# A change to a kernel

A Trainium2 kernel in Tile. Each change is traced through the code before it is run; then its result is given, and at the end why.

## The inputs

From the reference program:

~~~python
D_MODEL = 1024
BATCH = 1
SEQ = 512
DEPTH = 1
DILATED_GROUPS = ((128, 1), (512, 4), (2048, 16))
N_ATT_GROUPS = 3
ATT_HEADS_PER_GROUP = 4
ATT_HEAD_DIM = 128
ATT_WIDTH = N_ATT_GROUPS * ATT_HEADS_PER_GROUP * ATT_HEAD_DIM
ATT_OUT_WIDTH = ATT_HEADS_PER_GROUP * ATT_HEAD_DIM
ATT_Q_BLOCK = 128
ROPE_THETA = 500000.0
ROPE_DIMS = ATT_HEAD_DIM // 4
MLSTM_HEADS = 4
MLSTM_WIDTH = D_MODEL
MLSTM_HEAD_DIM = MLSTM_WIDTH // MLSTM_HEADS
MLSTM_CHUNK = 64
CONV_WIDTH = 4
D_FF = ((8 * D_MODEL // 3 + 127) // 128) * 128
RMS_EPS = 1e-6
COL_SIZES = (ATT_WIDTH, ATT_WIDTH, ATT_WIDTH, 2 * MLSTM_WIDTH, MLSTM_WIDTH, MLSTM_WIDTH,
             MLSTM_HEADS, MLSTM_HEADS, D_MODEL, D_MODEL)
IN_WIDTH = 3 * ATT_WIDTH + 4 * MLSTM_WIDTH + 2 * MLSTM_HEADS + 2 * D_MODEL
DEPTH_2 = 2
N_MIXERS = 2
N_HEADS = 16
HEAD_DIM = 64
N_KV_HEADS = 4
GROUP = N_HEADS // N_KV_HEADS
IDX_HEADS = 8
IDX_DIM = 64
TOPK_MAX = 256
Q_BLOCK = 128
ROPE_THETA_2 = 10000.0
CONV_WIDTH_2 = 3
def setup_inputs(seed=0):
    out = dict(first_inputs(seed))
    for name, value in second_inputs(seed + 1).items():
        if name != "x":
            out[name + "_2"] = value
    return out
def setup_inputs(seed=0):
    import zlib
    import numpy as np
    out = dict(_drawn_inputs(seed))
    spreads = {}
    factors = {'conv_b': 8.0,
     'mlstm_i_bias': 64.0,
     'ffn2_post_g': 3.201,
     'norm1_g_2': 6.359,
     'norm2_g_2': 8.0,
     'attn_q_norm_g_2': 8.0,
     'attn_k_norm_g_2': 8.0,
     'idx_k_ln_g_2': 8.0,
     'idx_k_ln_b_2': 8.0}
    for name, (base, spread) in spreads.items():
        noise = np.random.default_rng([zlib.crc32(name.encode()), seed]).standard_normal(out[name].shape)
        drawn = base * np.exp(spread * noise) if base else spread * noise
        out[name] = __import__('jax').numpy.asarray(drawn.astype(out[name].dtype))
    for name, factor in factors.items():
        out[name] = (out[name] * factor).astype(out[name].dtype)
    return out
~~~

## The kernel

This version passes the check below. Parts that the changes do not touch are left out, as marked.

~~~python
import math
from contextlib import ExitStack
import numpy as np
import concourse.bass as bass
import concourse.tile as tile
from concourse import mybir
from concourse._compat import with_exitstack
F32 = mybir.dt.float32
F32R = mybir.dt.float32r
BF = mybir.dt.bfloat16
I32 = mybir.dt.int32
AF = mybir.ActivationFunctionType
ALU = mybir.AluOpType
AX = mybir.AxisListType
P = 128
S = 512
D = 1024
ND = D // P
NT = S // P
DFF = 2816
EPS = 1e-6
NEG = -1e30
STAGES = ("ffn1", "mix", "ffn2", "dsa", "ffn3", "conv", "ffn4")
MIX_COLS = {}
# ... lines 25 to 29 left out
DSA_COLS = {"q": 0, "k": 1024, "v": 1280, "qi": 1536, "ki": 2048, "wi": 2112}
C_ID, C_INV, C_PERM, C_ZSEL, C_EXP, C_MASK, C_ROPC, C_ROPS, C_END = (
    0, 128, 130, 258, 458, 714, 1866, 2378, 2890)
C_KEEP = C_PERM
# ... lines 34 to 60 left out
class Weights:
    NRAW, NHL = 3, 4
    def __init__(self, nc, raw_pool, hl_pool, plan):
        self.nc, self.rp, self.hp = nc, raw_pool, hl_pool
        self.units = []
        self.chunks = []
        for key, src, kt, cols, subs in plan:
            self.chunks.append((src, kt, cols, len(self.units) + len(subs)))
            for s in subs:
                self.units.append((key, len(self.chunks) - 1, s))
        self.raw = {}
        self.parts = {}
        self.n_load = self.n_split = self.n_take = self.n_done = 0
        self.pool_lo = False
    def _load(self):
        src, kt, cols, _ = self.chunks[self.n_load]
        t = self.rp.tile([P, kt, cols], F32, tag="raw", name=f"raw{self.n_load}")
        self.nc.sync.dma_start(t, src)
        self.raw[self.n_load] = t
        self.n_load += 1
    def _loads(self):
        whole = 0
        if self.n_split < len(self.units):
            whole = self.units[self.n_split][1]
        else:
            whole = len(self.chunks)
        while self.n_load < min(len(self.chunks), whole + self.NRAW):
            self._load()
    def pump(self, most=None):
# ... lines 90 to 93 left out
        while self.n_split < limit:
# ... lines 95 to 98 left out
            hi = self.hp.tile(shape, F32R, tag="whi", name=f"whi{self.n_split}")
            lo = self.hp.tile(shape, F32R, tag="wlo", name=f"wlo{self.n_split}")
# ... lines 101 to 106 left out
    def take(self, key):
        if self.n_split <= self.n_take:
            self.pump()
        assert self.units[self.n_take][0] == key, (self.units[self.n_take][0], key)
        got = self.parts.pop(self.n_take)
        self.n_take += 1
        return got
    def done(self, n=1):
        self.n_done += n
        self.pump()
def chunk_T(key, w, k0, kt, c0, cols):
    src = w[k0 * P:(k0 + kt) * P, c0:c0 + cols].rearrange("(k p) c -> p k c", p=P)
    subs = [(0, kt, c, min(c + P, cols)) for c in range(0, cols, P)]
    return (key, src, kt, cols, subs)
def chunk_N(key, w, k0, kt, c0, cols):
    src = w[k0 * P:(k0 + kt) * P, c0:c0 + cols].rearrange("(k p) c -> p k c", p=P)
    subs = [(k, k + 2, 0, cols) for k in range(0, kt, 2)]
    return (key, src, kt, cols, subs)
HALVES = ((0, 12), (12, 10))
def plan_ffn(n, wg, wu, wd):
    plan = []
    for t0, nt in HALVES:
        for c in range(t0, t0 + nt, 2):
            plan.append(chunk_T(n, wg, 0, ND, c * P, 256))
            plan.append(chunk_T(n, wu, 0, ND, c * P, 256))
        for c in range(0, D, 256):
            plan.append(chunk_T(n, wd, t0, nt // 2, c, 256))
            plan.append(chunk_T(n, wd, t0 + nt // 2, nt // 2, c, 256))
    return plan
def plan_mix(A):
    w = A["w_in"][0]
    C = MIX_COLS
    plan = []
    for g in range(3):
        plan += [chunk_N("mix", w, k, 4, C["v"] + 512 * g, 512) for k in (0, 4)]
    for hh in range(4):
        for n in ("q", "k"):
            plan += [chunk_T("mix", w, 0, ND, C[n] + 512 * g + P * hh, P) for g in range(3)]
    def qk(n):
        return [chunk_T("mix", w, 0, ND, C["qk"] + o + 256 * n, 256) for o in (0, 1024)]
    plan += [chunk_T("mix", w, 0, ND, C["ga"] + 256 * n, 256) for n in range(4)]
    plan += qk(0)
    for g in range(2):
        plan += [chunk_N("mix", w, k, 4, C["vm"] + 512 * g, 512) for k in (0, 4)]
    for n in range(1, 4):
        plan += qk(n)
    plan += [chunk_T("mix", A["w_att_branch"][0], 0, 4, P * d, 256) for d in range(0, ND, 2)]
    for n in range(4):
        plan.append(chunk_T("mix", w, 0, ND, C["om"] + 256 * n, 256))
    for d in range(0, ND, 2):
        plan.append(chunk_T("mix", w, 0, ND, C["gm"] + P * d, 256))
        plan.append(chunk_T("mix", A["w_mlstm_branch"][0], 0, ND, P * d, 256))
    for d in range(0, ND, 2):
        plan.append(chunk_T("mix", A["w_out"][0], 0, ND, P * d, 256))
    return plan
def plan_dsa(A):
    w = A["attn_w_in_2"][0]
    C = DSA_COLS
    plan = [chunk_T("dsa", w, 0, ND, C["qi"] + 256 * c, 256) for c in range(2)]
    plan.append(chunk_T("dsa", w, 0, ND, C["ki"], 72))
    plan += [chunk_T("dsa", w, 0, ND, C["k"], 256), chunk_T("dsa", w, 0, ND, C["v"], 256)]
    plan += [chunk_T("dsa", w, 0, ND, C["q"] + 256 * c, 256) for c in range(4)]
    plan += [chunk_T("dsa", A["attn_w_out_2"][0], 0, ND, 256 * c, 256) for c in range(4)]
    return plan
def plan_conv(A):
    w = A["conv_w_in_2"][0]
    plan = []
    for d in range(0, ND, 2):
        for n in (1, 2, 0):
            plan.append(chunk_T("conv", w, 0, ND, D * n + P * d, 256))
    plan += [chunk_T("conv", A["conv_w_out_2"][0], 0, ND, 256 * c, 256) for c in range(4)]
    return plan
@with_exitstack
def body(ctx: ExitStack, tc: tile.TileContext, A: dict, consts: bass.AP, out: bass.AP,
# ... lines 181 to 184 left out
    cp = ctx.enter_context(tc.tile_pool(name="cst", bufs=1))
    bp = ctx.enter_context(tc.tile_pool(name="big", bufs=1))
    rawp = ctx.enter_context(tc.tile_pool(name="raw", bufs=Weights.NRAW))
    hlp = ctx.enter_context(tc.tile_pool(name="hl", bufs=Weights.NHL))
    tp = ctx.enter_context(tc.tile_pool(name="tmp", bufs=4))
    sp = ctx.enter_context(tc.tile_pool(name="side", bufs=2))
    sp1 = ctx.enter_context(tc.tile_pool(name="side1", bufs=2))
    cl = ctx.enter_context(tc.tile_pool(name="col", bufs=8))
    pmm = ctx.enter_context(tc.tile_pool(name="pmm", bufs=4, space=bass.MemoryType.PSUM))
    pbg = ctx.enter_context(tc.tile_pool(name="pbg", bufs=1, space=bass.MemoryType.PSUM))
    uniq = [0]
    def nm(s):
        uniq[0] += 1
        return f"{s}_{uniq[0]}"
    def big(tag, dt=F32, shape=(P, S)):
        return bp.tile(list(shape), dt, tag=tag, name=nm(tag))
    def tmp(shape=(P, S), dt=F32):
        return tp.tile(list(shape), dt, tag="t", name=nm("t"))
    def side(tag, shape, dt=F32):
        return sp.tile(list(shape), dt, tag=tag, name=nm(tag))
    def colt(shape=(P, 4)):
        return cl.tile(list(shape), F32, tag="col", name=nm("col"))
    def pm():
        return pmm.tile([P, S], F32, tag="mm", name=nm("mm"))
    def pb(tag):
        return pbg.tile([P, 1024], F32, tag=tag, name=nm(tag))
    plan = []
# ... lines 212 to 225 left out
    W = Weights(nc, rawp, hlp, plan)
# ... lines 227 to 231 left out
    cst = cp.tile([P, C_KEEP], F32, tag="cst", name="cst")
    nc.scalar.dma_start(cst, consts[:, 0:C_KEEP])
    ident = cst[:, C_ID:C_ID + P]
    masks = cp.tile([P, 1152], BF, tag="masks", name="masks")
    nc.gpsimd.dma_start(masks, consts[:, C_MASK:C_MASK + 1152])
    dram = ctx.enter_context(tc.tile_pool(name="dram", bufs=1, space=bass.MemoryType.DRAM))
    inv_col, sgn_col = cst[:, C_INV:C_INV + 1], cst[:, C_INV + 1:C_INV + 2]
    W.pump()
    ones = cp.tile([P, P], F32, tag="ones", name="ones")
    nc.vector.memset(ones, 1.0)
    mhalf = cp.tile([P, 4], F32, tag="mhalf", name="mhalf")
# ... lines 243 to 263 left out
    gb = cp.tile([P, 1], F32, tag="gb", name="gb")
# ... lines 265 to 267 left out
    cA = cp.tile([P, P], F32, tag="cA", name="cA")
    cB = cp.tile([P, P], F32, tag="cB", name="cB")
    for rows, cols in ((rowsA, cA), (rowsB, cB)):
        ps = pm()
        nc.tensor.transpose(ps[:, :P], rows, ident)
        nc.vector.tensor_copy(cols, ps[:, :P])
    def gcol(n, d, n_cols=1):
        c = colA[n] + d
        return cA[:, c:c + n_cols]
    half_post = {}
    for n in ("ffn1_post_g", "ffn2_post_g"):
        half_post[n] = cp.tile([P, ND], F32, tag="h" + n, name="h" + n)
        nc.vector.tensor_scalar(half_post[n], gcol(n, 0, ND), 0.5, None, op0=ALU.mult)
    X = [big(f"X{d}") for d in range(ND)]
    table = [None]
    def act(o, i, f, **kw):
        want = "nle" if f in (AF.Exp, AF.Ln) else "silu" if f == AF.Silu else "sig" if f == AF.Sigmoid else "sin" if f == AF.Sin else None
        if want is not None and want != table[0]:
            if want == "nle":
                nc.scalar.preload_act_table_set("natural_log_exp_and_others")
            table[0] = want
        nc.scalar.activation(o, i, f, **kw)
    csilu = cp.tile([P, ND], F32, tag="csilu", name="csilu")
    act(csilu, cB[:, 64:72], AF.Silu)
    class Sums:
        def __init__(self, tag):
            self.tag = tag
            self.n = 0
        def add(self, t, final, eng=None):
            if self.n == 0:
                self.acc = side("acc", (P, S))
                nc.scalar.activation(self.acc, t, AF.Square)
            else:
                sq = side("sq", (P, S))
                nc.scalar.activation(sq, t, AF.Square)
                if final:
                    self.sq = sq
                else:
                    (eng or nc.vector).tensor_tensor(self.acc, self.acc, sq, op=ALU.add)
            self.n += 1
        def columns(self):
            ps = self.ps = pb("A")
            for i, t in enumerate((self.acc, self.sq)):
                for j in range(NT):
                    nc.tensor.matmul(ps[:, P * j:P * (j + 1)], t[:, P * j:P * (j + 1)], ones,
                                     start=(i == 0 and j == 0), stop=(i == 1), skip_group_check=True)
            v, y, z = colt(), colt(), colt()
            nc.vector.tensor_scalar(v, ps[:, 0:S:P], 1.0 / D, EPS, op0=ALU.mult, op1=ALU.add)
# ... lines 316 to 320 left out
        def spread(self):
            ps = self.ps
            for j in range(NT):
                nc.tensor.matmul(ps[:, S + P * j:S + P * (j + 1)], self.r[:, j:j + 1].to_broadcast([P, P]),
                                 ident, start=True, stop=True)
            return ps[:, S:2 * S]
        def rstd(self):
            self.columns()
            return self.spread()
    def mm3(ps, whi, wlo, hhi, hlo, start, stop):
        nc.tensor.matmul(ps, whi, hhi, start=start, stop=False)
        nc.tensor.matmul(ps, whi, hlo, start=False, stop=False)
        nc.tensor.matmul(ps, wlo, hhi, start=False, stop=stop)
    side_work = []
    slow_work = []
    deferred = []
    def step():
        todo, deferred[:] = deferred[:], []
        for f in todo:
            f()
        if side_work:
            try:
                next(side_work[0])
            except StopIteration:
                side_work.pop(0)
    n_slow = [0]
    def slow_step():
        n_slow[0] += 1
        for _ in range(2 if n_slow[0] % 6 == 0 else 1):
            if slow_work and not side_work:
                try:
                    next(slow_work[0])
                except StopIteration:
                    slow_work.pop(0)
    def finish_side():
        while side_work or deferred:
            step()
    def one_T(key, rhs, m=P):
        hi, lo = W.take(key)
        ps = pm()
        n = len(rhs)
        for k in range(n):
            mm3(ps[:m], hi[:, k, :], lo[:, k, :], rhs[k][0], rhs[k][1], k == 0, k == n - 1)
        return ps
    def proj_T(key, n, rhs, evac, group=0, m=P, late=None, got=None):
        K = len(rhs)
        if group:
            parts = [W.take(key) for _ in range(group)]
            pss = [pm() for _ in range(group)]
            cut = K - 3
            for k in range(cut):
                for (hi, lo), ps in zip(parts, pss):
                    mm3(ps, hi[:, k, :], lo[:, k, :], rhs[k][0], rhs[k][1], k == 0, False)
            for c, ((hi, lo), ps) in enumerate(zip(parts, pss)):
                for k in range(cut, K):
                    mm3(ps, hi[:, k, :], lo[:, k, :], rhs[k][0], rhs[k][1], False, k == K - 1)
                if late is None:
                    evac(c, ps)
                else:
                    if c == 0:
                        late.columns()
                    if c == group - 2:
                        got(late.spread())
                        for b in range(c):
                            evac(b, pss[b])
                    if c >= group - 2:
                        evac(c, ps)
                W.done()
        for c in range(group, n):
            ps = one_T(key, rhs, m)
            step()
            evac(c, ps)
            W.done()
            slow_step()
    def proj_N(key, kt, lhs, evac, mids=()):
        pss = [pm() for _ in range(NT)]
        for k0 in range(0, kt, 2):
            hi, lo = W.take(key)
            order = [(k, j) for k in range(k0, k0 + 2) for j in range(NT)]
            if k0 + 2 == kt:
                order = [(k, j) for j in range(NT) for k in range(k0, k0 + 2)]
            for k, j in order:
                ahi, alo = lhs(k, j)
                s, e = k == 0, k == kt - 1
                nc.tensor.matmul(pss[j], ahi, hi[:, k - k0, :], start=s, stop=False)
                nc.tensor.matmul(pss[j], ahi, lo[:, k - k0, :], start=False, stop=False)
                nc.tensor.matmul(pss[j], alo, hi[:, k - k0, :], start=False, stop=e)
                if e and j < len(mids) and mids[j]:
# ... lines 409 to 414 left out
        W.done()
    def split(hi, lo, src):
        nc.scalar.copy(hi, src)
        nc.vector.tensor_tensor(lo, src, hi.bitcast(F32), op=ALU.subtract)
    def h_tiles():
        return [(big(f"H{d}", F32R), big(f"L{d}", F32R)) for d in range(ND)]
    xs = [None]
    def x_done(d):
        if d == 0:
            xs[0] = Sums("x")
        xs[0].add(X[d], d == ND - 1, nc.gpsimd if d < 5 else nc.vector)
    def gain_only(n):
        H = h_tiles()
        def make(d):
            hi, lo = H[d]
            g = gcol(n, d)
            nc.scalar.activation(hi, X[d], AF.Copy, scale=g)
            nc.vector.scalar_tensor_tensor(lo, X[d], g, hi.bitcast(F32), op0=ALU.mult, op1=ALU.subtract)
        return H, make
    def to_sbuf(ps, tag):
        t = big(tag)
        nc.scalar.copy(t, ps)
        return t
    def normed(gains, shift=None):
        H = h_tiles()
        R = xs[0].rstd()
# ... lines 441 to 456 left out
    def ffn(key, H, late, down):
        R = None
        def got(ps):
            nonlocal R
            R = to_sbuf(ps, "R")
# ... lines 462 to 464 left out
            def evac(c, ps):
                q, up, i = c // 4, (c % 4) // 2, c % 2
                if not up:
                    s = tmp()
                    if late is not None:
                        nc.vector.tensor_tensor(s, ps, R, op=ALU.mult)
                        act(s, s, AF.Silu)
                    else:
                        act(s, ps, AF.Silu)
                    sil[2 * q + i] = s
                else:
                    s = sil.pop(2 * q + i)
                    nc.vector.tensor_tensor(s, s, ps, op=ALU.mult)
                    if late is not None:
                        nc.gpsimd.tensor_tensor(s, s, R, op=ALU.mult)
                    split(*acts[2 * q + i], s)
# ... lines 481 to 495 left out
    def post_norm(F, sums, gains, make=None):
        R = sums.rstd()
        Rs = to_sbuf(R, "R")
        for d in range(ND):
            if d % 2:
                nc.gpsimd.tensor_tensor(F[d], F[d], Rs, op=ALU.mult)
            else:
                nc.vector.tensor_tensor(F[d], F[d], R, op=ALU.mult)
            nc.vector.scalar_tensor_tensor(X[d], F[d], gains(d), X[d], op0=ALU.mult, op1=ALU.add)
            if make:
                make(d)
            x_done(d)
    def ffn_block1(n, H, following):
        F = [None] * ND
        sums = Sums("f")
        def down(half, d, ps):
            if half == 0:
                F[d] = big(f"F{d}")
                nc.scalar.copy(F[d], ps)
            else:
                nc.vector.tensor_tensor(F[d], F[d], ps, op=ALU.add)
                sums.add(F[d], d == ND - 1, nc.gpsimd if d < 5 else nc.vector)
# ... lines 518 to 520 left out
        H, make = gain_only(following) if following else (None, None)
# ... lines 522 to 524 left out
    arow = cp.tile([P, P], F32, tag="arow", name="arow")
    modc = cp.tile([P, 96], F32, tag="modc", name="modc")
    gsc = cp.tile([P, 4, ND], F32, tag="gsc", name="gsc")
    def modulation(layers=(0, 1)):
        todo = [(layer, cg, k) for layer in layers for cg in range(8) for k in range(ND)]
        loaded = {}
        def load(i):
            if i < len(todo):
                layer, cg, k = todo[i]
                loaded[i] = side("ada_w", (P, 768))
                nc.gpsimd.dma_start(loaded[i], A["ada_w_2"][layer, k * P:(k + 1) * P, 768 * cg:768 * (cg + 1)])
        waiting = []
        def reduce(layer, cg, acc):
            ps = pb("A")
            nc.tensor.matmul(ps[0:1, 0:512], ones[:, 0:1], acc[:, 0:512], start=True, stop=True)
            nc.tensor.matmul(ps[0:1, 512:768], ones[:, 0:1], acc[:, 512:768], start=True, stop=True)
            for h in range(2):
                row = side("sq", (P, S))
                nc.scalar.copy(row[0:1, 0:384], ps[0:1, 384 * h:384 * (h + 1)])
                r0 = 48 * layer + 6 * cg + 3 * h
                nc.sync.dma_start(arow[r0:r0 + 3, :], row[0:1, 0:384])
        load(0)
        for i, (layer, cg, k) in enumerate(todo):
            load(i + 1)
            w = loaded.pop(i)
            if k == 0:
                acc = sp1.tile([P, 768], F32, tag="wide", name=nm("wide"))
# ... lines 552 to 554 left out
            if k == 1 and waiting:
                reduce(*waiting.pop())
            if k == ND - 1:
                waiting.append((layer, cg, acc))
            yield
        while waiting:
            reduce(*waiting.pop())
    def modulation_end():
        br = tmp((96, P))
        nc.sync.dma_start(br, A["ada_b_2"].rearrange("l (r p) -> (l r) p", p=P))
        nc.vector.tensor_tensor(br, arow[0:96], br, op=ALU.add)
        ps = pm()
        nc.tensor.transpose(ps[:, 0:96], br, ident[0:96, 0:96])
        nc.vector.tensor_copy(modc, ps[:, 0:96])
        for layer in range(2):
            for i, n in enumerate(("norm1_g_2", "norm2_g_2")):
                sc = modc[:, 48 * layer + 24 * i + 8:48 * layer + 24 * i + 16]
                nc.vector.scalar_tensor_tensor(gsc[:, 2 * layer + i, :], sc, 1.0,
                                               gcol(n, ND * layer, ND), op0=ALU.add, op1=ALU.mult)
    def mod(layer, what, d):
        c = 48 * layer + 8 * what + d
        return modc[:, c:c + 1]
    def ada_norm(layer, i):
        return normed(lambda d: gsc[:, 2 * layer + i, d:d + 1], lambda d: mod(layer, 3 * i, d))
    def gated(layer, i):
        def add(d, ps):
            nc.vector.scalar_tensor_tensor(X[d], ps, mod(layer, 3 * i + 2, d), X[d], op0=ALU.mult,
                                           op1=ALU.add)
        return add
    final_stage = stages[-1]
    def give(d):
        ps = pb("B")
        for j in range(NT):
            nc.tensor.transpose(ps[:, P * j:P * (j + 1)], X[d][:, P * j:P * (j + 1)], ident)
        o = tmp((P, NT, P))
        nc.scalar.copy(o, ps[:, 0:S])
        nc.sync.dma_start(out[0, :, P * d:P * (d + 1)].rearrange("(j p) c -> p j c", p=P), o)
    def ffn_block2(key, layer, is_last):
        H = ada_norm(layer, 1)
        add = gated(layer, 1)
        def down(half, d, ps):
            add(d, ps)
            if half:
                if is_last:
                    give(d)
                else:
                    x_done(d)
        ffn(key, H, None, down)
    def conv_block(layer):
        H = ada_norm(layer, 0)
        add = gated(layer, 0)
        Z = [(big(f"U{2 * i}", F32R), big(f"U{2 * i + 1}", F32R)) for i in range(ND)]
        hold = {}
        def evac(c, ps):
            dp, what, i = c // 6, (c % 6) // 2, c % 2
            d = 2 * dp + i
            if what == 0:
                hold[i] = tmp()
                nc.scalar.copy(hold[i], ps)
            elif what == 1:
                t = hold[i]
                nc.vector.tensor_tensor(t, t, ps, op=ALU.mult)
                y = tmp()
                c0 = colA["conv_w_2"]
                w = [cA[:, c0 + ND * j + d:c0 + ND * j + d + 1] for j in range(3)]
                nc.scalar.activation(y, t, AF.Copy, scale=w[2])
                nc.vector.scalar_tensor_tensor(y[:, 1:], t[:, :S - 1], w[1], y[:, 1:], op0=ALU.mult, op1=ALU.add)
                nc.vector.scalar_tensor_tensor(y[:, 2:], t[:, :S - 2], w[0], y[:, 2:], op0=ALU.mult, op1=ALU.add)
                hold[i] = y
            else:
                y = hold.pop(i)
                nc.vector.tensor_tensor(y, y, ps, op=ALU.mult)
                split(*Z[d], y)
        proj_T("conv", 24, H, evac, group=4)
        def evac_out(d, ps):
            add(d, ps)
            x_done(d)
        proj_T("conv", ND, Z, evac_out)
    def rstd_wide(out, v, t, scale, bias):
        act(t, v, AF.Ln, scale=scale, bias=bias)
        act(out, t, AF.Exp, scale=-0.5)
    def mixer(H, following):
        xsum = xs[0]
        keep = dram.tile([ND, P, S], F32, name="keep_x")
# ... lines 639 to 643 left out
        acol = cp.tile([P, NT, 4], F32, tag="acol", name="acol")
        gates_out = {}
        def gate_rows():
# ... lines 647 to 669 left out
            M = t2[0:4]
# ... lines 671 to 684 left out
        rcol = cp.tile([P, 2, 4], F32, tag="rcol", name="rcol")
        def norms():
            norm["R"] = R = to_sbuf(xsum.spread(), "R")
            nc.vector.tensor_copy(rcol[:, 0], xsum.r)
            ps = pb("B")
            for r in range(4):
                nc.tensor.transpose(ps[:, P * r:P * (r + 1)], R[:, r:S:4], ident)
            nc.vector.tensor_copy(rcol[:, 1], ps[:, 0:S:P])
# ... lines 693 to 698 left out
        R = norm["R"]
# ... lines 700 to 706 left out
        ps = pm()
# ... lines 708 to 713 left out
        QK = {}
        def att_heads(hh):
# ... lines 716 to 735 left out
            def transposed(pr):
                ps = pb("B")
                for b in range(6):
                    nc.tensor.transpose(ps[:, P * b:P * (b + 1)], pr[:, P * b:P * (b + 1)], ident)
                pt = sp1.tile([P, 768], F32, tag="wide", name=nm("wide"))
                nc.scalar.copy(pt, ps[:, 0:768])
                return ps[:, 768:896], pt
            def values(r, ps, pt):
                vs = [va[0, x] for x in range(4)] + [va[1, r], va[2, r]]
                for b, v in enumerate(vs):
                    nc.tensor.matmul(ps, v[:, vc], pt[:, P * b:P * (b + 1)], start=(b == 0), stop=(b == 5))
                hi, lo = att[hh]
                nc.scalar.copy(hi[:, r:S:4], ps)
                nc.vector.tensor_tensor(lo[:, r:S:4], ps, hi.bitcast(F32)[:, r:S:4], op=ALU.subtract)
# ... lines 750 to 762 left out
            def evac(c, ps, hh=hh):
                t = QK[hh][c]
                nc.vector.tensor_tensor(t.rearrange("p (r n) -> p n r", r=4), ps.rearrange("p (n r) -> p n r", r=4),
                                        R.rearrange("p (n r) -> p n r", r=4), op=ALU.mult)
                x1 = t[0:32]
                t1, t2 = side("acc", (P, S)), side("sq", (P, S))
                nc.vector.stream_shuffle(t2[0:32], x1, [(i + 16) % 32 for i in range(32)])
                nc.gpsimd.tensor_tensor(t1[0:32], x1, ropc[0:32], op=ALU.mult)
                nc.gpsimd.tensor_tensor(t2[0:32], t2[0:32], rops[0:32], op=ALU.mult)
                nc.vector.tensor_tensor(x1, t1[0:32], t2[0:32], op=ALU.add)
# ... lines 773 to 776 left out
        def evac_ga(d, ps):
            part[d] = big(f"X{d}")
            nc.vector.tensor_tensor(part[d], ps, R, op=ALU.mult)
        proj_T("mix", ND, H, evac_ga)
        def att_gates():
            for d in range(ND):
                act(part[d], part[d], AF.Sigmoid)
                if d % 4 == 3:
                    yield
        side_work.append(att_gates())
        qk = {}
        def qk_tile(n, i, is_k):
            o = 4 * n + i + 2 * is_k
            return big(f"U{o}" if o < 12 else f"U{o + 8}")
        def evac_qk(n):
            def evac(c, ps):
                is_k, i = c // 2, c % 2
                t = 8 * is_k + 2 * n + i
                x, y = tmp(), qk_tile(n, i, is_k)
                w = [cB[:, 16 * j + t:16 * j + t + 1] for j in range(4)]
                b = gcol("conv_b", t)
                nc.vector.tensor_tensor(x, ps, R, op=ALU.mult)
                nc.scalar.activation(y, x, AF.Identity, scale=w[3], bias=b)
                for sh in (1, 2, 3):
                    nc.vector.scalar_tensor_tensor(y[:, sh:], x[:, :S - sh], w[3 - sh], y[:, sh:],
                                                   op0=ALU.mult, op1=ALU.add)
                qk[n, is_k, i] = y
# ... lines 804 to 831 left out
            def score(ps, o, j):
                for i in range(2):
                    nc.tensor.matmul(ps[:, o:o + S - P * j], k[i][:, P * j:P * (j + 1)], q[i][:, P * j:],
                                     start=(i == 0), stop=(i == 1))
            def weigh(t, ps):
                nc.vector.scalar_tensor_tensor(t, ps, 1.0 / 16.0, t, op0=ALU.mult, op1=ALU.mult)
# ... lines 838 to 894 left out
        def sig(c, ps):
            s = gated_by[c] = tmp()
            nc.vector.tensor_tensor(s, ps, R, op=ALU.mult)
            act(s, s, AF.Sigmoid)
        proj_T("mix", ND, att, lambda d, ps: nc.vector.tensor_tensor(part[d], part[d], ps, op=ALU.mult))
        finish_side()
        ML = [None] * ND
        def evac_o(d, ps):
            n, i = d // 2, d % 2
            s = tmp()
            nc.vector.tensor_tensor(s, ps, R, op=ALU.mult)
            act(s, s, AF.Sigmoid)
            nc.vector.tensor_tensor(s, s, ml_raw[n][i], op=ALU.mult)
            tags = [(0, 1), (1, 1)] if i == 0 else [(0, 0), (1, 0)]
            def tag(j, is_k):
                o = 4 * n + j + 2 * is_k
                return f"U{o}" if o < 12 else f"U{o + 8}"
            ML[d] = (big(tag(*tags[0]), F32R), big(tag(*tags[1]), F32R))
            split(*ML[d], s)
# ... lines 914 to 917 left out
            def evac_ml(c, ps):
                d = dp + c
                s = gated_by.pop(c)
                nc.vector.tensor_tensor(s, s, ps, op=ALU.mult)
                e = nc.vector if d >= ND - 2 else nc.gpsimd
                e.tensor_tensor(part[d], part[d], s, op=ALU.add)
# ... lines 924 to 929 left out
        F = [None] * ND
        sums = Sums("y")
        def evac_out(d, ps):
            F[d] = big(f"F{d}")
            nc.scalar.copy(F[d], ps)
            sums.add(F[d], d == ND - 1, nc.gpsimd if d < 5 else nc.vector)
        proj_T("mix", ND, merged, evac_out, group=4)
        H, make = gain_only(following) if following else (None, None)
# ... lines 938 to 940 left out
    def angles():
# ... lines 942 to 954 left out
        for o, turn, add in ((cos, 0.25, math.pi / 2), (sin, 0.0, 0.0)):
# ... lines 956 to 968 left out
        trig["cos"], trig["sin"] = cos, sin
    def newton(y, v, scale, t):
        nc.vector.tensor_tensor(t, y, y, op=ALU.mult)
        nc.vector.scalar_tensor_tensor(t, v, -0.5 * scale, t, op0=ALU.mult, op1=ALU.mult)
        nc.vector.scalar_tensor_tensor(y, t, 1.5, y, op0=ALU.add, op1=ALU.mult)
    def dsa_block(layer):
        some = sp1.tile([P, 768], F32, tag="wide", name="dsa_consts")
        nc.scalar.dma_start(some[:, 0:C_MASK - C_ZSEL], consts[:, C_ZSEL:C_MASK])
        H = ada_norm(layer, 0)
        cos, sin = trig["cos"], trig["sin"]
        W.pool_lo = True
        wscale = 8.0 ** -0.5 * 64.0 ** -0.5
        def rope(raw, n=P, then=None):
            t = tmp()[0:n]
            for a in range(0, n, 64):
                nc.sync.dma_start(t[a:a + 32], raw[a + 32:a + 64])
                nc.sync.dma_start(t[a + 32:a + 64], raw[a:a + 32])
            nc.gpsimd.tensor_tensor(raw, raw, cos[0:n], op=ALU.mult)
            def rest():
                nc.gpsimd.tensor_tensor(t, t, sin[0:n], op=ALU.mult)
                nc.vector.tensor_tensor(raw, raw, t, op=ALU.add)
                if then:
                    deferred.append(then)
            deferred.append(rest)
        QI = [big(f"U{i}") for i in range(4)]
        kiA, kiB = big("U4"), big("U5")
        KZ = [(big(f"U{6 + 2 * g}"), big(f"U{7 + 2 * g}")) for g in range(4)]
        for a, b in [(kiA, kiB)] + KZ:
            nc.gpsimd.memset(a[64:128], 0.0)
            nc.gpsimd.memset(b[0:64], 0.0)
        def evac_qi(c, ps):
            nc.scalar.copy(QI[c], ps)
            rope(QI[c])
        proj_T("dsa", 4, H, evac_qi, group=4)
        wcol = cp.tile([P, P], F32, tag="arow", name="wcol")[:, 0:8 * NT].rearrange("p (j h) -> p j h", h=8)
        def evac_ki(c, ps):
            raw = big("F4")
            nc.scalar.copy(raw[0:72], ps[0:72])
            x = raw[0:64]
            def rest():
                pw = pm()
                for j in range(NT):
                    nc.tensor.transpose(pw[:, 72 * j:72 * (j + 1)], raw[0:72, P * j:P * (j + 1)], ident[0:72, 0:72])
                p1 = pm()
                nc.tensor.matmul(p1[0:64], ones[0:64, 0:64], x, start=True, stop=True)
                nc.vector.scalar_tensor_tensor(x, p1[0:64], -1.0 / 64, x, op0=ALU.mult, op1=ALU.add)
                nc.vector.tensor_scalar(wcol, pw[:, 0:288].rearrange("p (j c) -> p j c", c=72)[:, :, 64:72],
                                        wscale, None, op0=ALU.mult)
                v, y = side("sq", (P, S))[0:64], side("sq", (P, S))[0:64]
                nc.scalar.activation(v, x, AF.Square)
                def more():
                    p2 = pm()
                    nc.tensor.matmul(p2[0:64], ones[0:64, 0:64], v, start=True, stop=True)
                    nc.vector.tensor_scalar(v, p2[0:64], 1.0 / 64, EPS, op0=ALU.mult, op1=ALU.add)
                    act(y, v, AF.Ln)
                    act(y, y, AF.Exp, scale=-0.5)
                    newton(y, v, 1.0, side("acc", (P, S))[0:64])
                    nc.vector.tensor_tensor(x, x, y, op=ALU.mult)
                    nc.vector.tensor_scalar(x, x, cB[0:64, 74:75], cB[0:64, 75:76], op0=ALU.mult, op1=ALU.add)
                    def last():
                        nc.scalar.copy(kiA[0:64], x)
                        nc.scalar.copy(kiB[64:128], x)
                    rope(x, 64, last)
                deferred.append(more)
            deferred.append(rest)
        proj_T("dsa", 1, H, evac_ki, m=72)
        sel = [None] * NT
        sel_t = big("U22", BF, (P, 2, S))
        sel_u = big("U23", BF, (P, 2, S))
        sel[0] = masks[:, 896:1024]
        TAKEN = -3e38
        def select(j):
            n = P * (j + 1)
            sc = big(f"F{j}")
            for h in range(0, 8, 2):
                ps = pb("A")
                for i in range(2):
                    nc.tensor.matmul(ps[:, S * i:S * i + n], QI[h // 2][:, P * j:P * (j + 1)],
                                     (kiA, kiB)[i][:, 0:n], start=True, stop=True)
                for i in range(2):
                    w = wcol[:, j, h + i:h + i + 1]
                    t = side("sq", (P, S))
                    nc.scalar.activation(t[:, 0:n], ps[:, S * i:S * i + n], AF.Relu)
                    if h + i == 0:
                        nc.vector.tensor_scalar(sc[:, 0:n], t[:, 0:n], w, None, op0=ALU.mult)
                    else:
                        nc.vector.scalar_tensor_tensor(sc[:, 0:n], t[:, 0:n], w, sc[:, 0:n], op0=ALU.mult,
                                                       op1=ALU.add)
                if h % 4 == 2:
                    yield
            dg = sc[:, P * j:n]
            nc.gpsimd.affine_select(dg, dg, pattern=[[-1, P]], base=0, channel_multiplier=1,
                                    compare_op=ALU.is_ge, fill=NEG)
            for i in range(16):
                m8 = colt((P, 8))
                nc.vector.max(m8, sc[:, 0:n])
                nc.vector.match_replace(sc[:, 0:n], m8, sc[:, 0:n], TAKEN)
                if i % (6 - j) == 5 - j:
                    yield
            sel[j] = sel_t[:, j - 1] if j < 3 else sel_u[:, 0]
            nc.vector.tensor_scalar(sel[j][:, 0:n], sc[:, 0:n], -2e38, NEG, op0=ALU.is_gt, op1=ALU.mult)
        ss = pb("B")
        zsel = some[:, 0:200].rearrange("p (t h) -> p t h", h=20)
        kexp = [some[0:4, C_EXP - C_ZSEL + P * t:C_EXP - C_ZSEL + P * (t + 1)] for t in range(2)]
        def squares(t, ps, start, stop):
            sq = side("acc", (P, S))
            nc.scalar.activation(sq, ps, AF.Square)
            deferred.append(lambda: nc.tensor.matmul(ss[0:20, 0:S] if t >= 2 else ss[0:20, S:2 * S], zsel[:, t, :],
                                                     sq, start=start, stop=stop))
        kraw = [big("F5"), big("F0")]
        def evac_k(c, ps):
            nc.scalar.activation(kraw[c], ps, AF.Copy, scale=cB[:, 73:74])
            squares(c, ps, c == 0, c == 1)
            if c == 0:
                return
            def rest():
                v, y = tmp()[0:4], tmp()[0:4]
                nc.vector.tensor_scalar(v, ss[0:4, S:2 * S], 1.0 / 64, EPS, op0=ALU.mult, op1=ALU.add)
                act(y, v, AF.Ln)
                act(y, y, AF.Exp, scale=-0.5)
                newton(y, v, 1.0, tmp()[0:4])
                def more():
                    for t in range(2):
                        p1 = pm()
                        nc.tensor.matmul(p1, kexp[t], y, start=True, stop=True)
                        o = kraw[t]
                        nc.vector.tensor_tensor(o, o, p1, op=ALU.mult)
                        def last(t=t, o=o):
                            for i, (a, b) in ((0, KZ[2 * t]), (1, KZ[2 * t + 1])):
                                nc.scalar.copy(a[0:64], o[64 * i:64 * i + 64])
                                nc.scalar.copy(b[64:128], o[64 * i:64 * i + 64])
                        rope(o, then=last)
                deferred.append(more)
            deferred.append(rest)
        proj_T("dsa", 2, H, evac_k)
        V = [big("F6"), big("F7")]
        def evac_v(c, ps):
            raw = tmp()
            nc.scalar.copy(raw, ps)
            def rest():
                pt = pm()
                for j in range(NT):
                    nc.tensor.transpose(pt[:, P * j:P * (j + 1)], raw[:, P * j:P * (j + 1)], ident)
                for jj in range(2):
                    nc.scalar.copy(V[jj].rearrange("p (j c) -> p j c", j=2)[:, :, P * c:P * (c + 1)],
                                   pt[:, 256 * jj:256 * (jj + 1)].rearrange("p (j c) -> p j c", j=2))
            deferred.append(rest)
        proj_T("dsa", 2, H, evac_v)
        for j in (1, 2, 3):
            side_work.append(select(j))
        Q = [big(f"U{14 + i}") for i in range(8)]
        def evac_q(c, ps):
            nc.scalar.activation(Q[c], ps, AF.Copy, scale=cB[:, 72:73])
            squares(2 + c, ps, c == 0, c == 7)
            rope(Q[c])
        proj_T("dsa", 8, H, evac_q)
        step()
        step()
        rows = tmp()
        nc.scalar.copy(rows[0:20], ss[0:20, 0:S])
        ps = pm()
        for j in range(NT):
            nc.tensor.transpose(ps[:, 20 * j:20 * (j + 1)], rows[0:20, P * j:P * (j + 1)], ident[0:20, 0:20])
        v, rq, t = tmp(), big("R", F32, (P, 80)), tmp()
        nc.vector.tensor_scalar(v[:, 0:80], ps[:, 0:80], 1.0 / 64, EPS, op0=ALU.mult, op1=ALU.add)
        act(t[:, 0:80], v[:, 0:80], AF.Ln)
        act(rq, t[:, 0:80], AF.Exp, scale=-0.5)
        newton(rq, v[:, 0:80], 1.0, t[:, 0:80])
        nc.vector.tensor_scalar(rq, rq, -(64.0 ** -0.5), None, op0=ALU.mult)
        O = [(big(f"H{i}", F32R), big(f"L{i}", F32R)) for i in range(8)]
        units = [(j, hp) for j in range(NT) for hp in range(8)]
        probs, trans = {}, {}
        def scores(u):
# ... lines 1142 to 1144 left out
            for i in range(2):
                ps = pm()
                nc.tensor.matmul(ps[:, 0:n], Q[hp][:, P * j:n], KZ[hp // 2][i][:, 0:n], start=True, stop=True)
                pss.append(ps)
            prs = []
            for i in range(2):
                pr = side(("acc", "sq")[i], (P, S))[:, 0:n]
                m, l = colt((P, 1)), colt((P, 1))
                c = 20 * j + 4 + 2 * hp + i
                nc.vector.tensor_tensor_reduce(pr, pss[i][:, 0:n], sel[j][:, 0:n], rq[:, c:c + 1], 3e38, ALU.add,
                                               ALU.min, m)
                act(pr, pr, AF.Exp, scale=-1.0, bias=m, accum_out=l)
                nc.vector.reciprocal(l, l)
                nc.gpsimd.tensor_scalar(pr, pr, l, 0.0, op0=ALU.mult, op1=ALU.add)
                prs.append(pr)
            probs[u] = prs
        def transposed(u):
            j, hp = units[u]
            n = P * (j + 1)
            ps = pb("AB"[u % 2])
            trans[u] = []
            for i, pr in enumerate(probs.pop(u)):
                for b in range(j + 1):
                    nc.tensor.transpose(ps[:, S * i + P * b:S * i + P * (b + 1)], pr[:, P * b:P * (b + 1)], ident)
                pt = side("ada_w", (P, 768)) if i else sp1.tile([P, 768], F32, tag="wide", name=nm("wide"))
                nc.scalar.copy(pt[:, 0:n], ps[:, S * i:S * i + n])
                trans[u].append(pt)
        def values(u):
            j, hp = units[u]
            pts = trans.pop(u)
            ob = pm()
            kv = hp // 2
            for b in range(j + 1):
# ... lines 1178 to 1184 left out
        for u in range(len(units) + 2):
            if u < len(units):
                while sel[units[u][0]] is None:
                    step()
                scores(u)
            if 0 <= u - 2:
                values(u - 2)
            if 0 <= u - 1 < len(units):
                transposed(u - 1)
            step()
        W.pool_lo = False
        add = gated(layer, 0)
        def evac_out(d, ps):
            add(d, ps)
            x_done(d)
        proj_T("dsa", ND, O, evac_out, group=4)
    pre = {"ffn1": "ffn1_pre_g", "mix": "mix_pre_g", "ffn2": "ffn2_pre_g"}
    H, make = gain_only(pre[stages[0]]) if stages[0] in pre else (None, None)
    for d in range(ND):
        ps = pm()
        for j in range(NT):
            nc.tensor.transpose(ps[:, P * j:P * (j + 1)], xn[j, d // 4][:, P * (d % 4):P * (d % 4 + 1)], ident)
# ... lines 1207 to 1210 left out
    mod_layers = [0, 1] if any(s in stages for s in STAGES[3:]) else []
    if "ffn1" not in stages:
        for _ in modulation(mod_layers):
            pass
    for n, st in enumerate(stages):
        following = pre.get(stages[n + 1]) if n + 1 < len(stages) else None
        if st in ("ffn1", "ffn2"):
            if mod_layers and "ffn1" in stages:
                if st == "ffn2" and "dsa" in stages:
                    slow_work.append(angles())
                slow_work.append(modulation([mod_layers.pop(0)]))
            H = ffn_block1(st, H, following)
        elif st == "mix":
            H = mixer(H, following)
        elif st == "dsa":
            if "ffn1" not in stages:
                modulation_end()
# ... lines 1228 to 1247 left out
_INS = ['x', 'ffn1_pre_g', 'ffn1_w_gate', 'ffn1_w_up', 'ffn1_w_down', 'ffn1_post_g', 'mix_pre_g',
# ... lines 1249 to 1254 left out
def build(inputs, first=0, last=len(STAGES)):
    import concourse.bacc as bacc
    nc = bacc.Bacc("TRN2", target_bir_lowering=False, num_devices=1)
    arrays, A = {}, {}
    for name in _INS:
        a = np.ascontiguousarray(inputs[name])
        arrays[f"in_{name}_dram"] = a
        A[name] = nc.dram_tensor(f"in_{name}_dram", a.shape, mybir.dt.from_np(a.dtype), kind="ExternalInput").ap()
    arrays["consts_dram"] = shape_constants()
    consts = nc.dram_tensor("consts_dram", arrays["consts_dram"].shape, F32, kind="ExternalInput").ap()
    out = nc.dram_tensor("out_0_dram", (1, S, D), F32, kind="ExternalOutput").ap()
# ... lines 1266 to 1268 left out
def kernel(**inputs):
    from concourse.bass_utils import run_bass_kernel_spmd
    nc, arrays = build(inputs)
    r = run_bass_kernel_spmd(nc, [arrays], core_ids=[0])
    return r.results[0]["out_0_dram"]
~~~

## The check

Each version is built for the chip and then run in the instruction-level simulator with its race detector on. The run must end, and the outputs must be finite and agree with the reference within bounds. A version can fail by a data race, a semaphore race, a deadlock, NaN or inf, wrong values, a read of memory that it has not written, or a refusal by the build. The simulator fills memory that was never written with NaN and refuses most reads of bytes that still belong to an earlier tile. Tile gives a tile its slot at its first write; tiles of one tag take their slots in the order in which the code first writes them, while other ready work may be reordered; a deadlock over slots is found when the kernel is built.

## Change 1, to the kernel above

~~~diff
--- before.py
+++ after.py
@@ -164,8 +164,9 @@
     C = DSA_COLS
     plan = [chunk_T("dsa", w, 0, ND, C["qi"] + 256 * c, 256) for c in range(2)]
     plan.append(chunk_T("dsa", w, 0, ND, C["ki"], 72))
-    plan += [chunk_T("dsa", w, 0, ND, C["k"], 256), chunk_T("dsa", w, 0, ND, C["v"], 256)]
+    plan.append(chunk_T("dsa", w, 0, ND, C["k"], 256))
     plan += [chunk_T("dsa", w, 0, ND, C["q"] + 256 * c, 256) for c in range(4)]
+    plan.append(chunk_T("dsa", w, 0, ND, C["v"], 256))
     plan += [chunk_T("dsa", A["attn_w_out_2"][0], 0, ND, 256 * c, 256) for c in range(4)]
     return plan
 def plan_conv(A):
@@ -334,15 +335,17 @@
     side_work = []
     slow_work = []
     deferred = []
+    pace = [1]
     def step():
         todo, deferred[:] = deferred[:], []
         for f in todo:
             f()
-        if side_work:
-            try:
-                next(side_work[0])
-            except StopIteration:
-                side_work.pop(0)
+        for _ in range(pace[0]):
+            if side_work:
+                try:
+                    next(side_work[0])
+                except StopIteration:
+                    side_work.pop(0)
     n_slow = [0]
     def slow_step():
         n_slow[0] += 1
@@ -1054,8 +1057,7 @@
                     else:
                         nc.vector.scalar_tensor_tensor(sc[:, 0:n], t[:, 0:n], w, sc[:, 0:n], op0=ALU.mult,
                                                        op1=ALU.add)
-                if h % 4 == 2:
-                    yield
+                yield
             dg = sc[:, P * j:n]
             nc.gpsimd.affine_select(dg, dg, pattern=[[-1, P]], base=0, channel_multiplier=1,
                                     compare_op=ALU.is_ge, fill=NEG)
@@ -1063,8 +1065,7 @@
                 m8 = colt((P, 8))
                 nc.vector.max(m8, sc[:, 0:n])
                 nc.vector.match_replace(sc[:, 0:n], m8, sc[:, 0:n], TAKEN)
-                if i % (6 - j) == 5 - j:
-                    yield
+                yield
             sel[j] = sel_t[:, j - 1] if j < 3 else sel_u[:, 0]
             nc.vector.tensor_scalar(sel[j][:, 0:n], sc[:, 0:n], -2e38, NEG, op0=ALU.is_gt, op1=ALU.mult)
         ss = pb("B")
@@ -1073,8 +1074,10 @@
         def squares(t, ps, start, stop):
             sq = side("acc", (P, S))
             nc.scalar.activation(sq, ps, AF.Square)
-            deferred.append(lambda: nc.tensor.matmul(ss[0:20, 0:S] if t >= 2 else ss[0:20, S:2 * S], zsel[:, t, :],
-                                                     sq, start=start, stop=stop))
+            def add():
+                nc.tensor.matmul(ss[0:20, 0:S] if t >= 2 else ss[0:20, S:2 * S], zsel[:, t, :], sq,
+                                 start=start, stop=stop)
+            deferred.append(lambda: deferred.append(add))
         kraw = [big("F5"), big("F0")]
         def evac_k(c, ps):
             nc.scalar.activation(kraw[c], ps, AF.Copy, scale=cB[:, 73:74])
@@ -1082,7 +1085,7 @@
             if c == 0:
                 return
             def rest():
-                v, y = tmp()[0:4], tmp()[0:4]
+                v, y = tmp()[0:4], sp1.tile([P, 768], F32, tag="wide", name=nm("wide"))[0:4, 0:S]
                 nc.vector.tensor_scalar(v, ss[0:4, S:2 * S], 1.0 / 64, EPS, op0=ALU.mult, op1=ALU.add)
                 act(y, v, AF.Ln)
                 act(y, y, AF.Exp, scale=-0.5)
@@ -1099,8 +1102,16 @@
                                 nc.scalar.copy(b[64:128], o[64 * i:64 * i + 64])
                         rope(o, then=last)
                 deferred.append(more)
-            deferred.append(rest)
+            deferred.append(lambda: deferred.append(lambda: deferred.append(rest)))
         proj_T("dsa", 2, H, evac_k)
+        for j in (1, 2, 3):
+            side_work.append(select(j))
+        pace[0] = 4
+        Q = [big(f"U{14 + i}") for i in range(8)]
+        def evac_q(c, ps):
+            nc.scalar.activation(Q[c], ps, AF.Copy, scale=cB[:, 72:73])
+            squares(2 + c, ps, c == 0, c == 7)
+            rope(Q[c])
         V = [big("F6"), big("F7")]
         def evac_v(c, ps):
             raw = tmp()
@@ -1113,17 +1124,8 @@
                     nc.scalar.copy(V[jj].rearrange("p (j c) -> p j c", j=2)[:, :, P * c:P * (c + 1)],
                                    pt[:, 256 * jj:256 * (jj + 1)].rearrange("p (j c) -> p j c", j=2))
             deferred.append(rest)
+        proj_T("dsa", 8, H, evac_q)
         proj_T("dsa", 2, H, evac_v)
-        for j in (1, 2, 3):
-            side_work.append(select(j))
-        Q = [big(f"U{14 + i}") for i in range(8)]
-        def evac_q(c, ps):
-            nc.scalar.activation(Q[c], ps, AF.Copy, scale=cB[:, 72:73])
-            squares(2 + c, ps, c == 0, c == 7)
-            rope(Q[c])
-        proj_T("dsa", 8, H, evac_q)
-        step()
-        step()
         rows = tmp()
         nc.scalar.copy(rows[0:20], ss[0:20, 0:S])
         ps = pm()
@@ -1135,6 +1137,7 @@
         act(rq, t[:, 0:80], AF.Exp, scale=-0.5)
         newton(rq, v[:, 0:80], 1.0, t[:, 0:80])
         nc.vector.tensor_scalar(rq, rq, -(64.0 ** -0.5), None, op0=ALU.mult)
+        pace[0] = 1
         O = [(big(f"H{i}", F32R), big(f"L{i}", F32R)) for i in range(8)]
         units = [(j, hp) for j in range(NT) for hp in range(8)]
         probs, trans = {}, {}
@@ -1193,6 +1196,7 @@
                 transposed(u - 1)
             step()
         W.pool_lo = False
+        finish_side()
         add = gated(layer, 0)
         def evac_out(d, ps):
             add(d, ps)
~~~

### Trace

1. The diff, hunk by hunk.
   - `plan_dsa`: the v chunk moves behind the four q chunks (raw/whi/wlo order).
   - `step`: runs up to `pace[0]` side-work items instead of one.
   - `select`: yields after each head pair and after each of the 16 max rounds (PSUM tag A; tags sq, col, F1 to F3).
   - `squares`: its matmul into `ss` (PSUM tag B) is deferred one step longer, so its `acc` tile lives longer.
   - K's `rest`: `y` moves from tag t to `wide`, and `rest` runs two steps later.
   - `select` generators are queued and `pace[0] = 4` is set right after the k projection. Q projects before V, and the two bare `step()` calls go.
   - `pace[0] = 1` after `rq`; `finish_side()` before the output projection.

2. Weight order. `plan_dsa` now yields qi (4 units), ki (1), k (2), q (8), v (2), out (8). The calls run evac_qi, evac_ki, evac_k, evac_q, evac_v, evac_out. All keys are "dsa", so the assert in `take` could not notice a swap, but both orders agree: q units meet `evac_q` and v units meet `evac_v`.

3. `acc` tag, 2 slots. Lq0 is appended at evac_q(0), becomes `add` at the step of c=1, and runs at the step of c=2, before evac_q(2) writes its own square. At a middle trip, c=4, the live squares are sq3 and sq4; sq2's matmul ran in c=4's step. At k, sq_k0 and the newton scratch of the ki `more` share the two slots; the scratch ends inside `more`, before sq_k1 is written. Two slots suffice.

4. `ss` order. evac_k(0) leaves L0. The k c=1 step turns it into add0; evac_k(1) appends L1 and R1. The q c=0 step runs add0, turns L1 into add1 and R1 into R2. The q c=1 step runs add1 and R2 appends `rest`. The q c=2 step runs `rest`, which reads `ss[0:4, S:2 * S]` after both adds. For q, the last add comes from evac_q(7): v c=0's step appends it, v c=1's step runs it. `rows` is copied after that, so the two removed `step()` calls are replaced for this sum.

5. `wide` tag, 2 slots. `some` holds one through zsel and kexp; `y` takes the other until `more` at q c=3. The next printed `wide` writers are in `transposed`, after the last zsel matmul. In tag t, the q c=3 peak is the q2 rope scratch plus the two K rope scratches; q2's ends before q3's is written. Four slots hold.

6. V. evac_v(1)'s `rest` stays in `deferred` after the projection. The loop's u=0 pass calls `step()`, which writes V; `values(0)` comes only at u=2. Part of `values` is left out, but its call is not reached earlier. K's copies (`last`) run by q c=5, before any `scores`. These closings hold.

7. The moved start of `select`. Its first work is `nc.tensor.matmul(ps[:, S * i:S * i + n], QI[h // 2][:, P * j:P * (j + 1)], (kiA, kiB)[i][:, 0:n], ...)`, over all 128 partitions of kiA and kiB. Who has written them by then? The memsets write only `a[64:128]` and `b[0:64]`. The remaining halves come from `last` in evac_ki: `nc.scalar.copy(kiA[0:64], x)` and `nc.scalar.copy(kiB[64:128], x)`.

8. How many steps does `last` need? `step` snapshots `deferred`, so anything appended while it runs waits for the next call. In `proj_T` with group 0, `step()` precedes `evac`. The ki projection has n=1, so evac_ki's `rest` is pending after it. Then:
   - k c=0 step: `rest` runs, appends `more`.
   - k c=1 step: `more` runs, calls `rope(x, 64, last)`, which appends rope's own `rest`.
   - q c=0 step: rope's `rest` runs, and `if then: deferred.append(then)` appends `last`.
   - q c=1 step: `last` runs and writes kiA[0:64] and kiB[64:128].

9. Does side work start before that? `side_work.append(select(j))` now sits directly behind `proj_T("dsa", 2, H, evac_k)`. The q c=0 step handles its deferred list, then enters `for _ in range(pace[0])` with pace 4 in that same call. The first `next` starts select(1), n=256: h=0 uses QI[0] and reads kiA[:, 0:256] and kiB[:, 0:256]. The yield after each pair gives h=0, 2, 4, 6 in the four passes, so all of j=1's score matmuls are emitted in the q c=0 step. `last` is emitted one step later.

10. Before the change, the two steps of the v projection (c=0: rope's `rest`, c=1: `last`) lay between k and the queueing of `select`. Moving v behind q removed those two steps. The q c=0 step supplies one of them, and pace 4 uses it at once.

11. Could Tile reorder the reads behind the copies? Tile orders accesses by code order. The matmuls come first, so the copies become writes after reads and wait for the matmuls. No line makes the matmuls wait for a later write. Tags U4 and U5 have bufs=1 and served the mixer's `qk_tile`; the new tiles take the slot at the memset, so partitions 0 to 63 of kiA are unwritten by this tile and carry older bytes. Since the tile already has its slot from the memset, the read has a valid address, and the order is fixed, so this is neither a race nor a wait that cannot end.

12. `finish_side()` after the unit loop: `sel[3]` is awaited earlier, so it mostly drains remnants. The generator sets `sel[j]` before ending; nothing there adds a fault.

13. Weighing. The sums, slots and V ordering close. The read of kiA[0:64] and kiB[64:128] in select(1) precedes their only writer by one `step()` on every schedule. The simulator refuses most reads of bytes still owned by an earlier tile; that read is met before any NaN or wrong score can reach the output. The forecast is a read of unwritten memory.

Verdict before the run: it reads memory that it has not written, or goes out of bounds (chance of passing: 3 in 100).

### Result

The version read memory that it had not written, or went out of bounds.

~~~text
RuntimeError: Attempt to read data for sbuf tensor U4_1159_10406 (id: 1538) accessed memory that's potentially conflicting with
  - U4_1003_9077 (line 201, id: 1326)
~~~

## Trying a fix

Steps 8 and 9 found it. U4_1159 (id 1538) is kiA; U4_1003 (line 201, id 1326) is the earlier owner of those bytes. Only the queueing of `select` comes too soon; postponing it until after `last` keeps the new projection order and pace.

~~~diff
--- before.py
+++ after.py
@@ -1105,6 +1105,5 @@
             deferred.append(lambda: deferred.append(lambda: deferred.append(rest)))
         proj_T("dsa", 2, H, evac_k)
-        for j in (1, 2, 3):
-            side_work.append(select(j))
+        deferred.append(lambda: deferred.append(lambda: side_work.extend([select(j) for j in (1, 2, 3)])))
         pace[0] = 4
         Q = [big(f"U{14 + i}") for i in range(8)]
~~~

In the q c=0 step rope's `rest` appends `last` ahead of the new inner lambda. The q c=1 step therefore writes both halves before `select` is queued and started. Nine steps at pace 4 give 36 of 63 advances; the unit loop supplies the rest, its `while` waiting where needed. Tags A and sq are emptied before each yield. Left-out lines of `scores` and `values` remain the main risk. Chance of passing: 87 in 100.

The patched version passed the check.

The run confirms that queueing `select` one step later removes the refused read and that no other fault shows in the simulator; the patched version was not run on a chip. The patch cures the fault, since `last` is emitted before any score matmul. It gives up the side work of the q c=0 step. The delay still depends on a step count; a flag that `last` sets and `select` awaits would tie the two directly.

## Why change 1 failed

The rule is from the check, and the message shows it: the simulator refuses most reads of bytes that still belong to an earlier tile. Whether the write comes before the read follows from the code order, because a matmul emitted before a copy does not wait for it. In the passing kernel the v projection's two steps stood between the k projection and the queueing of `select`.

No run on a chip is shown. By the code order, the score matmuls would read bytes that an earlier tile left, and the copies come too late to help, so block 1's mask `sel[1]` would be built from wrong scores.

The trace in hindsight. Steps 7 to 9 decided it: they found the writer of the missing halves and set the four passes of `select(1)` one step ahead of it. Step 10's account of the two lost steps holds too. The patched version bears them out, since it changes nothing but when `select` is queued.

The message bears out step 13: the read was refused as another tile's bytes, not met as NaN. Which code made `U4_1003_9077` stays open: `qk_tile` and `evac_o` of the mixer use that tag, and lines of `ffn`, which runs between the mixer and `dsa_block`, are left out. Step 6 rested partly on the left-out body of `values`; the passing run shows no fault there.

To carry over. When a change drops or moves projections whose `step()` calls drain a chain of deferred closures, or raises how much side work one step runs, count the steps until the last deferred write of each tile and compare with the first step that reads it, partition halves included.
